# Two-layer transformer with gated FFNs and a four-branch token mixer

A Trainium2 kernel in Tile, and a series of changes to it. Each change is traced through the code, then its result is given.

`run` keeps the eight blocks of `self.x` in SBUF and passes them through `ffn`, `mix` and `ffn` for each of two layers, over 512 tokens split into two halves of 256; the last `mix` and the last `ffn` update only the second half. Most weights arrive through `piece`, which loads 1024 columns on the sync queue and splits them into high and low parts. TensorE multiplies them in the three products of `mm3` and accumulates in PSUM banks drawn by tag. ScalarE and VectorE empty the banks, and `turn` overlaps the end of one stage with the norms and the new `H` of the next, half by half. Background generators for tables, modulations, gates and projections are interleaved by `pace` and `fill`, while Tile derives every wait from the tile accesses and hands out slots per tag.

## The inputs

The reference program's inputs, by name, type and shape:

~~~text
x: float32 [1, 256, 1024]
c: float32 [1, 1024]
ctx: float32 [1, 256, 1024]
c_ctx: float32 [1024]
w_ada: float32 [2, 1024, 9216]
b_ada: float32 [2, 9216]
norm_pre: float32 [2, 3, 1024]
norm_post: float32 [2, 3, 1024]
ffn_w1: float32 [2, 2, 1024, 2816]
ffn_w3: float32 [2, 2, 1024, 2816]
ffn_w2: float32 [2, 2, 2816, 1024]
w_in: float32 [2, 1024, 6496]
s5_lambda_re: float32 [2, 2, 16, 64]
s5_lambda_im: float32 [2, 2, 16, 64]
s5_log_dt: float32 [2, 2, 16]
s5_b_re: float32 [2, 2, 16, 64, 16]
s5_b_im: float32 [2, 2, 16, 64, 16]
s5_c_re: float32 [2, 2, 16, 16, 64]
s5_c_im: float32 [2, 2, 16, 16, 64]
s5_d: float32 [2, 256]
s5_w_glu: float32 [2, 256, 256]
mla_q_norm: float32 [2, 192]
mla_w_uq: float32 [2, 192, 384]
mla_kv_norm: float32 [2, 128]
mla_w_ukv: float32 [2, 128, 512]
hgrn_lb_raw: float32 [2, 2, 256]
hgrn_o_norm: float32 [2, 64]
gqa_q_norm: float32 [2, 64]
gqa_k_norm: float32 [2, 64]
w_branch: float32 [2, 4, 256, 1024]
w_out: float32 [2, 1024, 1024]
~~~

## The kernel

This version passes the check below. Parts that the changes do not touch are left out, as marked.

~~~python
from contextlib import ExitStack
import numpy as np
import concourse.bass as bass
from concourse import mybir
F32 = mybir.dt.float32
F32R = mybir.dt.float32r
I32 = mybir.dt.int32
AF = mybir.ActivationFunctionType
ALU = mybir.AluOpType
AX = mybir.AxisListType
PSUM = bass.MemoryType.PSUM
P = 128
D = 1024
KB = D // P
NTOK = 512
NCTX = 256
DFF = 2816
FB = DFF // P
EPS = 1e-6
DEPTH = 2
CTX_T = (0, NCTX)
LAT_T = (NCTX, NTOK)
ALL_T = (0, NTOK)
O_U, O_CQ, O_CKV, O_KR = 0, 256, 448, 576
O_QC, O_VC, O_FF, O_FB, O_GC = 608, 864, 1120, 1376, 1632
O_QD, O_KD, O_VD, O_GATE = 1888, 2144, 2272, 2400
P_QD, P_VD, P_CQ, P_CKV, P_QC, P_FF, P_FB, P_GC, P_VC, P_U, P_GATE = 0, 3, 4, 6, 7, 9, 11, 13, 15, 17, 19
BACK = 0
FIRST = (P_FF, P_FB, P_QC, P_GC)
HEADS_D = (0, 2, 1, 3)
def w2_block_order():
    two = [(kb, m0 + m) for m0 in range(0, KB - 4, 2) for kb in range(FB) for m in range(2)]
    return two + [(kb, m) for m in range(KB - 4, KB) for kb in range(FB)]
def blocks_of(w):
    r, c = w.shape
    return np.asarray(w).reshape(r // P, P, c // P, P).transpose(0, 2, 1, 3)
def pieces_of(blocks):
    b = np.asarray(blocks)
    n = b.shape[0]
    return np.ascontiguousarray(b.reshape(n // 8, 8, P, P).transpose(0, 2, 1, 3).reshape(n // 8, P, 8 * P))
def col_piece(w, cols):
    return w[:, cols].reshape(KB, P, P).transpose(1, 0, 2).reshape(P, KB * P)
def rope_const(rot_dim):
    n_rows = NCTX // 64
    rows = np.repeat(np.arange(n_rows, dtype=np.float32), 64)
    cols = np.tile(np.arange(64, dtype=np.float32), n_rows)
    half = rot_dim // 2
    q = rot_dim // 4
    inv = (np.float32(10000.0) ** (-np.arange(0, half, 2, dtype=np.float32) / np.float32(half))).astype(np.float32)
    ang = np.concatenate([rows[:, None] * inv] * 2 + [cols[:, None] * inv] * 2, axis=-1).astype(np.float32)
    sign = np.where(np.arange(rot_dim) // q % 2 == 0, np.float32(-1), np.float32(1))
    return np.cos(ang).T.astype(np.float32), (np.sin(ang) * sign).T.astype(np.float32)
def lay_out(inp):
    inp = {k: np.asarray(v) for k, v in inp.items()}
    A = {}
# ... lines 56 to 95 left out
    rope[:, 0], rope[:, 1] = (np.tile(t, (2, 1)) for t in rope_const(64))
# ... lines 97 to 117 left out
    mv[:, :, 3] = np.tile(inp["gqa_q_norm"], (1, 2))
    mv[:, :, 4] = np.tile(inp["gqa_k_norm"], (1, 2))
    mv[:, :, 5] = np.tile(inp["hgrn_o_norm"], (1, 2))
# ... lines 121 to 145 left out
    A["hmask"] = np.tile(hm.transpose(2, 0, 1, 3), (4, 1, 1, 1))
# ... lines 147 to 153 left out
class Kern:
    def __init__(self, ctx, tc, A, out, dbg=None, upto=None):
        self.ctx, self.tc, self.nc, self.A, self.out = ctx, tc, tc.nc, A, out
        self.dbg = dbg or (lambda name, ap: None)
        self.upto = upto
        self.n = 0
        pool = lambda name, bufs, **k: ctx.enter_context(tc.tile_pool(name=name, bufs=bufs, **k))
# ... lines 161 to 168 left out
        self.s5_dram = [{k: self.drp.tile(list(v), F32, name=f"s5{k}{l}") for k, v in sh.items()} for l in range(DEPTH)]
        self.fillers = []
        self.sx = {}
        self.ahead = []
        self.owed = 0.0
        self.mark, self.back = 0, BACK
        self.beside = []
        self.slow = iter(())
        self.helped = (4, 6, 7)
        self.skew, self.early = 5, 8
        self.later = 200
    def nm(self, s):
        self.n += 1
        return f"{s}{self.n}"
    def u(self, name, dt=F32, tag="u"):
        return self.slots[tag].tile([P, 512], dt, tag=tag, name=self.nm(name))
    def ps(self, name, tag="a"):
        return self.banks[tag].tile([P, 512], F32, tag=tag, name=self.nm(name))
    def fill(self, n):
        self.owed += n
        n = int(self.owed)
        self.owed -= n
        tc = self.tc
        now = tc.cur_priority
        tc.cur_priority = max(self.mark, now + self.back)
        while n > 0 and self.fillers:
            try:
                next(self.fillers[0])
                n -= 1
            except StopIteration:
                self.fillers.pop(0)
        self.mark = tc.cur_priority
        tc.cur_priority = now
    def pace(self):
        for st in self.beside:
            st[2] += st[1]
            while st[2] >= 1:
                st[2] -= 1
                next(st[0], None)
    def finish(self):
        for st in self.beside:
            for _ in st[0]:
                pass
        self.beside = []
    def behind(self, gen):
        tc = self.tc
        done, mark = False, 0
        while not done:
            now = tc.cur_priority
            tc.cur_priority = max(mark, now + self.later)
            try:
                next(gen)
            except StopIteration:
                done = True
            mark, tc.cur_priority = tc.cur_priority, now
            yield
    def drain(self, gen=None):
        while self.fillers and (gen is None or gen in self.fillers):
            self.fill(1)
    def rsqrt(self, v, shape, tag):
        nc = self.nc
        s = self.small.tile(shape, I32, tag=tag + "s", name=self.nm("rs"))
        y = self.small.tile(shape, F32, tag=tag + "y", name=self.nm("ry"))
        t = self.small.tile(shape, F32, tag=tag + "t", name=self.nm("rt"))
        nc.vector.tensor_scalar(s, v.bitcast(I32), 1, None, op0=ALU.logical_shift_right)
        nc.vector.tensor_scalar(y.bitcast(I32), s, -1, 0x5F3759DF, op0=ALU.mult, op1=ALU.add)
        for _ in range(3):
            nc.vector.tensor_tensor(t, y, y, op=ALU.mult)
            nc.vector.scalar_tensor_tensor(t, t, -0.5, v, op0=ALU.mult, op1=ALU.mult)
            nc.vector.scalar_tensor_tensor(y, t, 1.5, y, op0=ALU.add, op1=ALU.mult)
        return y
    def stat(self, ps, o, acc, toks):
        a, b = toks
        for j in range((b - a) // P):
            self.nc.tensor.matmul(ps[:, o + j : o + j + 1], acc[:, a + j * P : a + (j + 1) * P], self.ones[:, :1],
                                  start=True, stop=True, skip_group_check=True)
    def cast(self, r, n, rs, o):
        rb = self.ps("rb", "h")
        for j in range(n):
            self.nc.tensor.matmul(rb[:, j * P : (j + 1) * P], r[:, j : j + 1].to_broadcast([P, P]), self.ident,
                                  start=True, stop=True, skip_group_check=True)
        self.nc.scalar.copy(rs[:, o : o + n * P], rb[:, : n * P])
    def split(self, hi, lo, src, scale=1.0):
        if scale == 1.0:
            self.nc.scalar.copy(hi, src)
            self.nc.vector.tensor_tensor(lo, src, hi.bitcast(F32), op=ALU.subtract)
        else:
            self.nc.scalar.activation(hi, src, AF.Copy, scale=scale)
            self.nc.vector.scalar_tensor_tensor(lo, src, scale, hi.bitcast(F32), op0=ALU.mult, op1=ALU.subtract)
    def piece(self, dram):
        raw = self.wraw.tile([P, 1024], F32, tag="raw", name=self.nm("raw"))
        self.nc.sync.dma_start(raw, dram)
        hi = self.wsp.tile([P, 1024], F32R, tag="whi", name=self.nm("whi"))
        lo = self.wsp.tile([P, 1024], F32R, tag="wlo", name=self.nm("wlo"))
        self.split(hi, lo, raw)
        return hi, lo
    def mm3(self, ps, w, x, start, stop):
        (wh, wl), (xh, xl) = w, x
        mm = self.nc.tensor.matmul
        mm(ps, wh, xh, start=start, stop=False, skip_group_check=True)
        mm(ps, wh, xl, start=False, stop=False, skip_group_check=True)
        mm(ps, wl, xh, start=False, stop=stop, skip_group_check=True)
    def setup(self):
        nc, A = self.nc, self.A
        const = lambda name, shape: self.cpool.tile(shape, F32, name=name)
        cT = const("cT", [P, KB, 2])
        nc.sync.dma_start(cT, A["cT"])
        self.cS = const("cS", [P, KB, 32])
        nc.vector.memset(self.cS, 0.0)
        nc.scalar.activation(self.cS[:, :, :2], cT, AF.Silu)
        self.x = [self.u("x", tag="x") for _ in range(KB)]
        for kb in range(KB):
            (nc.scalar if kb % 2 else nc.sync).dma_start(self.x[kb], A["xT"][:, kb])
        cst = const("cst", [P, 2 * P + 4])
        nc.sync.dma_start(cst, A["cst"])
        self.ident, self.ones = cst[:, :P], cst[:, P : 2 * P]
        self.hsel, self.qsel = cst[:, 2 * P : 2 * P + 2], cst[:, 2 * P + 2 :]
        self.mod = [[None] * 9 for _ in range(DEPTH)]
        self.gpre = self.vectors("norm_pre", 24, [0])
    def vectors(self, name, w, layers):
        res = []
        for l in layers:
            t = self.cpool.tile([P, w], F32, name=f"{name}{l}")
            self.nc.sync.dma_start(t, self.A[name][l])
            res.append(t)
        return res
    def lower_bounds(self):
        nc = self.nc
        t = self.cpool.tile([P, 2, DEPTH, 2], F32, name="lbr")
        nc.sync.dma_start(t, self.A["lbr"])
        m = self.cpool.tile([P, 2, 2], F32, name="lbm")
        z = self.cpool.tile([P, 2, 2], F32, name="lbz")
        nc.vector.tensor_tensor(m, t[:, :, 0], t[:, :, 1], op=ALU.max)
        for l in range(DEPTH):
            nc.vector.tensor_tensor(t[:, :, l], t[:, :, l], m, op=ALU.subtract)
        nc.scalar.activation(t, t, AF.Exp)
        nc.vector.tensor_tensor(z, t[:, :, 0], t[:, :, 1], op=ALU.add)
        nc.vector.reciprocal(z, z)
        for l in range(DEPTH):
            nc.vector.tensor_tensor(t[:, :, l], t[:, :, l], z, op=ALU.mult)
        self.lb = self.cpool.tile([P, 2, DEPTH, 2], F32, name="lb")
        self.om = self.cpool.tile([P, 2, DEPTH, 2], F32, name="om")
        nc.vector.tensor_copy(m, t[:, :, 0])
        for l in range(DEPTH):
            if l:
                nc.vector.tensor_tensor(m, m, t[:, :, l], op=ALU.add)
            nc.vector.tensor_tensor(self.lb[:, :, l], m, t[:, :, 0], op=ALU.subtract)
        nc.vector.tensor_scalar(self.lb, self.lb, 0.0, 1.0, op0=ALU.max, op1=ALU.min)
        nc.vector.tensor_scalar(self.om, self.lb, -1.0, 1.0, op0=ALU.mult, op1=ALU.add)
    def ada(self, l, j):
        nc = self.nc
        ps = self.ps("adaps", "f")
        for kb in range(KB):
            raw = self.wraw.tile([P, 1024], F32, tag="raw", name=self.nm("araw"))
# ... lines 323 to 334 left out
        m = self.cpool.tile([P, KB, 2], F32, name=f"mod{l}_{j}")
        src = pt[:, :256].rearrange("p (h q v) -> p q h v", h=2, q=4)
        b = self.small.tile([P, 8], F32, tag="bada", name=self.nm("bada"))
# ... lines 338 to 352 left out
    def halves(self, toks):
        return [(v, t) for v, t in ((0, CTX_T), (1, LAT_T)) if t[0] >= toks[0] and t[1] <= toks[1]]
    def new_h(self):
        return [(self.u("hh", F32R, "h"), self.u("hl", F32R, "h")) for _ in range(KB)]
    def begin(self, lag=2, first=2, spread=3, early=1):
        nc, tc, mark = self.nc, self.tc, 0
        hv = self.halves(ALL_T)
        m = self.mod[0][:2] = [self.cpool.tile([P, KB, 2], F32, name=f"mod0_{j}") for j in range(2)]
        H, ws, banks = self.new_h(), [], []
        def ada(ob):
            ps = self.ps("adaps", "f")
            raw = [self.u("araw", tag="f") for _ in range(4)]
            for i, t in enumerate(raw):
                (nc.scalar if ob >= spread and i % 2 == 0 else nc.sync).dma_start(t, self.A["w_ada0"][ob, :, 512 * i : 512 * i + 512])
            for kb in range(KB):
                q = kb % 4
                nc.tensor.matmul(
                    ps[32 * q : 32 * q + 32, :256], self.cS[:, kb], raw[kb // 2][:, 256 * (kb % 2) : 256 * (kb % 2) + 256],
                    start=kb < 4, stop=kb >= 4, tile_position=(0, 32 * q), skip_group_check=True)
            ev = self.u("adaev")
            nc.vector.tensor_copy(ev[:, :256], ps[:, :256])
            for j in range(2):
                nc.tensor.matmul(ps[:, 256 + 2 * j : 258 + 2 * j], ev[:, j * P : (j + 1) * P], self.qsel,
                                 start=True, stop=True, skip_group_check=True)
            nc.vector.tensor_scalar(m[0][:, ob], ps[:, 256:258], b[:, ob : ob + 1], None, op0=ALU.add)
            nc.vector.tensor_scalar(m[1][:, ob], ps[:, 258:260], b[:, 8 + ob : 9 + ob], 1.0, op0=ALU.add, op1=ALU.add)
            nc.vector.tensor_scalar(m[1][:, ob], m[1][:, ob], self.gpre[0][:, ob : ob + 1], None, op0=ALU.mult)
        def squares():
# ... lines 381 to 388 left out
            t = self.small.tile([P, 4], F32, tag="sx", name=self.nm("sx"))
# ... lines 390 to 395 left out
        b = self.small.tile([P, 16], F32, tag="bada0", name=self.nm("bada"))
# ... lines 397 to 418 left out
        return H, banks
    def pre_block(self, l, s, kb, H, half, rs):
        nc = self.nc
        v, (a, b) = half
# ... lines 423 to 428 left out
        nc.vector.scalar_tensor_tensor(
            hl[:, a:b], t[:, a:b], sh[:, kb, v : v + 1], hh[:, a:b].bitcast(F32), op0=ALU.add, op1=ALU.subtract)
    def post_block(self, l, s, m, ps, toks, nxt, tag="u"):
        nc = self.nc
        a, b = toks
        out = self.post
        gp = self.mod[l][3 * s + 2]
        if m not in out["y"]:
            out["y"][m] = self.u("ay")
        y = out["y"][m]
        for v, (p, q) in self.halves(toks):
            nc.scalar.activation(y[:, p:q], ps[:, p:q], AF.Identity, scale=gp[:, m, v : v + 1])
        def add(k, f):
            new = k not in out
            if new:
                out[k] = self.u("sqa")
            t = out[k] if m == 0 else self.u("sq", tag=tag)
            f(t[:, a:b])
            if m:
                nc.vector.tensor_tensor(out[k][:, a:b], out[k][:, a:b], t[:, a:b], op=ALU.add)
        add("yy", lambda t: nc.scalar.activation(t, ps[:, a:b], AF.Square))
        if nxt:
            add("xa", lambda t: nc.vector.tensor_tensor(t, self.x[m][:, a:b], y[:, a:b], op=ALU.mult))
            add("aa", lambda t: nc.scalar.activation(t, y[:, a:b], AF.Square))
    def norms(self, post, nxt, half):
        nc = self.nc
        v, (a, b) = half
        n = (b - a) // P
        st = self.ps("st", "h")
        for i, k in enumerate(("yy", "aa", "xa")[: 3 if nxt else 1]):
            self.stat(st, i * n, post[k], (a, b))
        t = self.small.tile([P, n], F32, tag=f"sv{n}", name=self.nm("sv"))
        nc.vector.tensor_scalar(t, st[:, :n], 1.0 / D, EPS, op0=ALU.mult, op1=ALU.add)
        r = self.rsqrt(t, [P, n], f"sr{n}")
        rs = self.u("rbs")
        if nxt:
            w = self.small.tile([P, n], F32, tag=f"sx{v}", name=self.nm("sx"))
            nc.vector.tensor_tensor(w, st[:, n : 2 * n], r, op=ALU.mult)
            nc.vector.scalar_tensor_tensor(w, st[:, 2 * n : 3 * n], 2.0, w, op0=ALU.mult, op1=ALU.add)
            nc.vector.tensor_tensor(w, w, r, op=ALU.mult)
            nc.vector.scalar_tensor_tensor(w, w, 1.0 / D, self.sx[v], op0=ALU.mult, op1=ALU.add)
            self.sx[v] = w
            r2 = self.rsqrt(w, [P, n], f"sr{n}")
        self.cast(r, n, rs, 0)
        if nxt:
            self.cast(r2, n, rs, n * P)
        return rs
    def lead(self, post, nxt, H, half, rs, blocks=range(KB)):
        nc = self.nc
        v, (a, b) = half
        w = b - a
        for m in blocks:
            y, x = post["y"][m][:, a:b], self.x[m][:, a:b]
            e = nc.gpsimd if m in self.helped else nc.vector
            e.tensor_tensor(y, y, rs[:, :w], op=ALU.mult)
            e.tensor_tensor(x, x, y, op=ALU.add)
            if nxt:
                self.pre_block(nxt[0], nxt[1], m, H, half, rs[:, w : 2 * w])
    def turn(self, toks, nxt, work, last, ahead=()):
        hv = self.halves(toks)
        H = None
        post = self.post
        held = []
        for i, dram in last:
            held.append((i, self.piece(dram)))
            work(*held[-1], hv[0])
        if nxt:
            H = self.new_h()
        rs = self.norms(post, nxt, hv[0])
        for i, w in held[-4:]:
            work(i, w, hv[1])
        for i, dram in last[:-4]:
            work(i, self.piece(dram), hv[1])
        self.lead(post, nxt, H, hv[0], rs, range(self.early))
        rb = [self.norms(post, nxt, half) for half in hv[1:]]
        self.lead(post, nxt, H, hv[0], rs, range(self.early, KB))
        self.ahead = [self.piece(w) for w in ahead]
        for half in hv[1:]:
            self.lead(post, nxt, H, half, rb.pop(0))
        return H
    def ffn(self, l, f, toks, H, nxt, ahead=(), begun=()):
        nc = self.nc
        a, b = toks
        s = 2 * f
        W = self.A["ffn"][2 * l + f]
        G, p13 = [], dict(enumerate(begun))
        hv = self.halves(toks)
        def up(i, w, rng):
            p, q = rng
            if i not in p13:
                p13[i] = self.ps("h13")
            for kb in range(KB):
                c = slice(kb * P, kb * P + P)
                hh, hl = H[kb]
                self.mm3(p13[i][:, p:q], (w[0][:, c], w[1][:, c]), (hh[:, p:q], hl[:, p:q]), kb == 0, kb == KB - 1)
        def act(m):
            t, gf = self.u("t"), self.u("gf")
            tag = "f" if m < 11 else "u"
            gh, gl = self.u("gh", F32R, tag), self.u("gl", F32R, tag)
            nc.scalar.activation(t[:, a:b], p13[2 * m][:, a:b], AF.Silu)
            nc.vector.tensor_tensor(gf[:, a:b], t[:, a:b], p13[2 * m + 1][:, a:b], op=ALU.mult)
            nc.scalar.copy(gh[:, a:b], gf[:, a:b])
            nc.vector.tensor_tensor(gl[:, a:b], gf[:, a:b], gh[:, a:b].bitcast(F32), op=ALU.subtract)
            G.append((gh, gl))
        NS = 4 if len(hv) > 1 or self.ahead else 0
        if begun:
            for m in range(NS // 2):
                act(m)
        elif NS:
            ws = self.ahead or [self.piece(W[i]) for i in range(NS)]
            self.ahead = []
            for _, rng in hv:
                for i in range(NS):
                    up(i, ws[i], rng)
            for m in range(NS // 2):
                act(m)
        for i in range(NS, 2 * FB):
            w = self.piece(W[i])
            self.pace()
            up(i, w, toks)
            if i % 2:
                act(i // 2)
        order = w2_block_order()
        self.post = {"y": {}}
        NP = len(order) // 8
        NT = NP - (self.skew if len(hv) > 1 else 0)
        ps, done = {}, {}
        def down(i, w, rngs):
            for n, (kb, m) in enumerate(order[8 * i : 8 * i + 8]):
                parts = [t for _, t in hv] if m >= KB - 3 else [toks]
                c = slice(n * P, n * P + P)
                gh, gl = G[kb]
                for p, q in parts:
                    if rngs is not None and (p, q) != rngs:
                        continue
                    k = done.get((m, p), 0)
                    done[m, p] = k + 1
                    if k == 0:
                        ps[m, p] = self.ps("y")
                    self.mm3(ps[m, p][:, p:q], (w[0][:, c], w[1][:, c]), (gh[:, p:q], gl[:, p:q]), k == 0, k == FB - 1)
                    if k == FB - 1:
                        self.post_block(l, s, m, ps[m, p], (p, q), nxt, "u" if rngs == hv[-1][1] else "h")
        for i in range(NT):
            w = self.piece(W[2 * FB + i])
            self.pace()
            down(i, w, None)
        return self.turn(toks, nxt, lambda i, w, half: down(i, w, half[1]), [(i, W[2 * FB + i]) for i in range(NT, NP)], ahead)
    def proj(self, l, idx, H, toks, tag="a", w=None, ps=None, steps=None):
        a, b = toks
        wh, wl = w or self.piece(self.A["win"][l, idx])
        if ps is None:
            ps = self.ps("pj", tag)
        for kb in range(KB):
            c = slice(kb * P, kb * P + P)
            hh, hl = H[kb]
            self.mm3(ps[:, a:b], (wh[:, c], wl[:, c]), (hh[:, a:b], hl[:, a:b]), kb == 0, kb == KB - 1)
            if kb in (2, 5):
                yield
        return ps
    def now(self, gen):
        while True:
            try:
                next(gen)
            except StopIteration as e:
                return e.value
    def proj_tok(self, l, idx, H, pick, tag="a"):
        W = [self.piece(self.A["win"][l, idx + i]) for i in range(2)]
        acc = []
        for b in range(2):
            ps = self.ps("tk", tag)
            for i, (wh, wl) in enumerate(W):
                for j in range(2):
                    o = ps[:, j * 256 : j * 256 + 256]
                    for k in range(4):
                        c = slice(k * 256, k * 256 + 256)
                        hh, hl = H[4 * i + k]
                        x = (pick(hh, 2 * b + j), pick(hl, 2 * b + j))
# ... lines 606 to 609 left out
    def headstat(self, blocks, sel, n, dim, toks, tag):
# ... lines 611 to 623 left out
        v = self.small.tile([P, w], F32, tag=f"sv{tag}", name=self.nm("hv"))
# ... lines 625 to 654 left out
    def attend(self, qs, ks, vs, scale, qtoks, out):
        nc = self.nc
        for j in range(qtoks[0] // P, qtoks[1] // P):
            nk = 2 if j < 2 else 4
            for hh, (q, k, v) in enumerate(zip(qs, ks, vs)):
# ... lines 660 to 662 left out
                m = self.small.tile([P, 4], F32, tag="am", bufs=4, name=self.nm("m"))
# ... lines 664 to 696 left out
    def gqa_proj(self, l, H, qtoks, tag):
        nc = self.nc
        mv = self.mvec[l]
        mask = [(p + 16) % 32 for p in range(32)]
        cos, sin = self.u("cos"), self.u("sin")
        nc.sync.dma_start(cos[:, :NCTX], self.A["rope"][:, 0])
        nc.sync.dma_start(sin[:, :NCTX], self.A["rope"][:, 1])
        qk = []
        for i in range(3):
            toks = qtoks if i < 2 else ALL_T
            a, b = toks
            ps = yield from self.proj(l, P_QD + i, H, toks, tag)
            t, sq = self.u("dq"), self.u("sq")
            nc.scalar.copy(t[:, a:b], ps[:, a:b])
            nc.scalar.activation(sq[:, a:b], ps[:, a:b], AF.Square)
            r = self.headstat([[(sq, P)]], self.hsel, 2, 64, toks, f"d{b-a}")
            rb = self.headcast(r, 0, 2, toks)
            g = mv[:, 3:4] if i < 2 else mv[:, 4:5]
            nc.vector.scalar_tensor_tensor(t[:, a:b], t[:, a:b], g, rb[:, a:b], op0=ALU.mult, op1=ALU.mult)
            self.ropef(t[:, NCTX:], cos[:, :NCTX], sin[:, :NCTX], mask)
            qk.append(t)
            yield
        ps = yield from self.proj(l, P_VD, H, ALL_T, tag)
        vt, V = self.u("vt"), self.u("vd")
        nc.scalar.copy(vt, ps)
        pt = self.ps("vtt", tag)
        for j in range(4):
            c = slice(j * P, (j + 1) * P)
            nc.tensor.transpose(pt[:, c], vt[:, c], self.ident)
        nc.vector.tensor_copy(V, pt)
        return qk, V.rearrange("p (j c) -> p j c", c=P)
    def gqa(self, qk, V, qtoks):
        Y = []
        for i in range(2):
            o = self.ps("od")
            yield from self.attend(
                [qk[i][:64], qk[i][64:]], [qk[2][:64], qk[2][64:]],
                [lambda kb, h=h: V[:, kb, 64 * h : 64 * h + 64] for h in range(2)],
                64 ** -0.5, qtoks, o)
            Y.append(self.keep_y(qtoks, o))
        return Y
    def keep_y(self, qtoks, ps):
        a, b = qtoks
        y = self.u("y")
        self.nc.scalar.copy(y[:, a:b], ps[:, a:b])
        return y
    def mla_proj(self, l, H, qtoks, tag):
        nc = self.nc
        mv = self.mvec[l]
        a, b = qtoks
        def load(dram, rows):
            raw, hi, lo = self.u("mw"), self.u("mwh", F32R), self.u("mwl", F32R)
            n = dram.shape[-1]
            nc.sync.dma_start(raw[:rows, :n], dram)
            self.split(hi[:rows, :n], lo[:rows, :n], raw[:rows, :n])
            return hi, lo
        R = slice(64, 96)
# ... lines 754 to 758 left out
        for i, (rows, toks) in enumerate(((P, qtoks), (96, ALL_T), (P, ALL_T))):
            c, d = toks
            ps = yield from self.proj(l, P_CQ + i, H, toks, tag)
            x, z = self.u("bc"), self.u("bs")
            nc.scalar.copy(x[:rows, c:d], ps[:rows, c:d])
            nc.scalar.activation(z[:rows, c:d], ps[:rows, c:d], AF.Square)
            t.append(x)
# ... lines 766 to 769 left out
        def norm(i, rows, col, r, toks):
            x = t[i]
            c, d = toks
            rb = self.headcast(r, 0, 1, toks)
            nh, nl = self.u("bnh", F32R), self.u("bnl", F32R)
            n = sq[i]
            nc.vector.scalar_tensor_tensor(
                n[:rows, c:d], x[:rows, c:d], mv[:rows, col : col + 1], rb[:rows, c:d], op0=ALU.mult, op1=ALU.mult)
            self.split(nh[:rows, c:d], nl[:rows, c:d], n[:rows, c:d])
            return nh, nl
        rk = self.headstat([[(sq[2], P)]], one, 1, P, ALL_T, "b512")
        nk = norm(2, P, 2, rk, ALL_T)
        yield
        wk = load(self.A["w_ukv"][l], P)
        Q, K, V = [], [], []
        for h in range(4):
            k = self.u("bk")
            pk = self.ps("pk", tag)
            c = slice(64 * h, 64 * h + 64)
            self.mm3(pk[:64], [x[:, c] for x in wk], nk, True, True)
            nc.vector.tensor_copy(k[:64], pk[:64])
            nc.scalar.copy(k[R], t[1][R])
            K.append(k[:96])
            yield
        for i in range(2):
            pv, v = self.ps("pv", tag), self.u("bv")
            for j in range(2):
                c = slice((2 * i + j) * P, (2 * i + j + 1) * P)
                self.mm3(pv[:, 256 * j : 256 * j + 256], [x[:, c] for x in nk], [x[:, 256:] for x in wk], j == 0, j == 1)
            nc.scalar.copy(v, pv)
            V.append(v)
            yield
# ... lines 802 to 804 left out
        wq = [load(self.A["w_uq"][l, :, 0], P), load(self.A["w_uq"][l, :64, 1], 64)]
        for h in range(4):
            q = self.u("bq")
            pq = self.ps("pq", tag)
            c = slice(96 * h, 96 * h + 96)
            self.mm3(pq[:96, a:b], [x[:, c] for x in wq[0]], [x[:, a:b] for x in nq[0]], True, False)
            self.mm3(pq[:96, a:b], [x[:64, c] for x in wq[1]], [x[:64, a:b] for x in nq[1]], False, True)
            nc.scalar.copy(q[:96, a:b], pq[:96, a:b])
            self.ropef(q[R, NCTX:], cos, sin, mask)
            Q.append(q[:96])
            yield
        return Q, K, V
    def mla(self, Q, K, V, qtoks):
        Y = []
        for i in range(2):
            o = self.ps("ob")
            hs = (2 * i, 2 * i + 1)
            val = lambda kb, h: V[kb // 2][:, 256 * (kb % 2) + 64 * h : 256 * (kb % 2) + 64 * h + 64]
            yield from self.attend(
                [Q[h] for h in hs], [K[h] for h in hs],
                [lambda kb, h=h: val(kb, h) for h in hs], 96 ** -0.5, qtoks, o)
            Y.append(self.keep_y(qtoks, o))
        return Y
    def hgrn_values(self, l, H, tag):
        acc = yield from self.proj_tok(l, P_VC, H, lambda h, j: h[:, j * P : (j + 1) * P], tag)
        V = []
        for i in range(2):
            v = self.u("vc")
            self.nc.scalar.copy(v, acc[i])
            V.append(v)
        return V
    def hgrn_proj(self, l, H, i, qtoks, banks, tag="a"):
        nc = self.nc
        act, vec = nc.scalar, nc.vector
        a, b = qtoks
        q, gt = self.u("cq"), {}
        nxt = iter(banks or ())
        def bank(idx, toks):
            if banks is not None:
                return next(nxt)
            return (yield from self.proj(l, idx, H, toks, tag))
        for d in range(2):
            ps = yield from bank((P_FF, P_FB)[d] + i, ALL_T)
            f, kk = self.u("cf"), self.u("ck")
            lb, om = self.lb[:, d, l, i : i + 1], self.om[:, d, l, i : i + 1]
            act.activation(f, ps, AF.Sigmoid)
            act.activation(kk, ps, AF.Sigmoid, scale=-1.0)
            vec.tensor_scalar(f, f, om, lb, op0=ALU.mult, op1=ALU.add)
            vec.tensor_scalar(kk, kk, om, None, op0=ALU.mult)
            gt[d] = (f, kk)
        ps = yield from bank(P_QC + i, qtoks)
        act.copy(q[:, a:b], ps[:, a:b])
        ps = yield from bank(P_GC + i, qtoks)
        g = self.u("cg")
        act.activation(g[:, a:b], ps[:, a:b], AF.Tanh, scale=0.5)
        vec.scalar_tensor_tensor(g[:, a:b], g[:, a:b], 1.0, ps[:, a:b], op0=ALU.add, op1=ALU.mult)
        return q, g, gt
    def hgrn(self, l, i, q, g, gt, V, qtoks):
# ... lines 863 to 870 left out
        S = self.u("cst")
# ... lines 872 to 880 left out
        for d in range(2):
            order = ((0, 1, 2, 3), (1, 0, 3, 2))[d]
            f, kk = gt[d]
            W = self.u("cw")
# ... lines 885 to 891 left out
            et, Q, Kd = self.small.tile([P, 4], F32, tag="et", name=self.nm("et")), self.u("cqd"), self.u("ckd")
# ... lines 893 to 917 left out
            ST = []
# ... lines 919 to 939 left out
            for bs in (64, 32):
# ... lines 941 to 944 left out
                for c in range(c0, 4):
                    for so, to in spots:
                        for hh in range(2):
                            R = rows(hh)
# ... lines 949 to 982 left out
            for hh in range(2):
                for j in range(4):
                    R = slice(32 * j, 32 * j + 32)
# ... lines 986 to 989 left out
        for hh in range(2):
            R = rows(hh)
# ... lines 992 to 1008 left out
    def cmul(self, o, x, y, t, eng=None):
        e = eng or self.nc.vector
        e.tensor_tensor(t[0], x[0], y[0], op=ALU.mult)
        e.tensor_tensor(t[1], x[1], y[1], op=ALU.mult)
        e.tensor_tensor(o[0], t[0], t[1], op=ALU.subtract)
        e.tensor_tensor(t[0], x[0], y[1], op=ALU.mult)
        e.tensor_tensor(t[1], x[1], y[0], op=ALU.mult)
        e.tensor_tensor(o[1], t[0], t[1], op=ALU.add)
# ... lines 1017 to 1041 left out
    def s5_tables(self, l):
# ... lines 1043 to 1045 left out
        def sm(name, w=16):
            i = 0 if used[0] + w <= 512 else 1
            used[i] += w
            return box[i][:, used[i] - w : used[i]]
# ... lines 1050 to 1113 left out
        D = self.s5_dram[l]
        G = {}
        for d in range(2):
            for hf in range(2):
# ... lines 1118 to 1120 left out
                bcv = lambda x: x[:, o].unsqueeze(2).to_broadcast(shp)
                def pwv(rev, lo):
                    w = [p[:, o, lo : lo + 8] for p in pw]
                    return [(x[:, :, ::-1] if rev else x).unsqueeze(3).to_broadcast(shp) for x in w]
# ... lines 1125 to 1143 left out
        for ri in range(2):
# ... lines 1145 to 1147 left out
            for par in range(2):
                R = slice(64 * par, 64 * par + 64)
# ... lines 1150 to 1157 left out
            def mm(o, d, ri, rhs, stop):
                nonlocal first
                nc.tensor.matmul(ps[:32, o : o + rhs.shape[-1]], bd[ri][:, 8 * d + gp], rhs, start=first, stop=stop, skip_group_check=True)
                first = False
# ... lines 1162 to 1216 left out
    def s5_in(self, l, H, tag):
        nc, vec, act, mm = self.nc, self.nc.vector, self.nc.scalar, self.nc.tensor.matmul
        acc = yield from self.proj_tok(l, P_U, H, lambda h, j: h.rearrange("p (c s) -> p s c", s=4)[:, j], "a")
        ut = [self.u("ut"), self.u("ut")]
        for i in range(2):
            for hf in range(2):
                src = acc[i].rearrange("p (s g m) -> p s g m", s=2, m=16)[:, :, 8 * hf : 8 * hf + 8]
                dst = ut[hf].rearrange("p (g s m) -> p s g m", s=4, m=16)[:, 2 * i : 2 * i + 2]
                (act.copy if hf else vec.tensor_copy)(dst, src)
        U = []
        for hf in range(2):
            ps, t = self.ps("us"), self.u("us")
            for g in range(8):
                for a in range(2):
                    mm(ps[64 * a : 64 * a + 64, 64 * g : 64 * g + 64], ut[hf][:, 64 * g : 64 * g + 64], self.ident[:, a::2],
                       start=True, stop=True, tile_position=(0, 64 * a), skip_group_check=True)
            act.copy(t, ps)
            U.append(t)
            yield
        return U
    def s5(self, l, U, qtoks):
        nc, vec, act, mm = self.nc, self.nc.vector, self.nc.scalar, self.nc.tensor.matmul
        D = self.s5_dram[l]
        qa, qb = qtoks
        tt = lambda o, p, q, op: vec.tensor_tensor(o, p, q, op=op)
        def load(src):
            t = self.u("s5l")
            nc.sync.dma_start(t, src)
            return t
        gu = lambda g: U[g // 8][:, 64 * (g % 8) : 64 * (g % 8) + 64]
        XP = {}
        seg = lambda t: t.rearrange("p (a s c) -> p a s c", a=8, s=2)
        for d in range(2):
            E = []
# ... lines 1251 to 1294 left out
        for hf in range(2):
            W = [load(D["W"].rearrange("s m g j -> (s m) (g j)")[:, 1024 * hf + 512 * i : 1024 * hf + 512 * i + 512]) for i in range(2)]
            G = {(d, ri): load(D["G"][d, ri, hf]) for d in range(2) for ri in range(2)}
            po = self.ps("s5o")
            for par in range(2):
                R = slice(64 * par, 64 * par + 64)
# ... lines 1301 to 1334 left out
        X = []
# ... lines 1336 to 1339 left out
        Y = []
# ... lines 1341 to 1349 left out
        return Y
    def gates(self, l, i, G, qtoks):
        a, b = qtoks
        for m in range(KB):
            ps = yield from self.proj(l, P_GATE + 8 * i + m, self.H, qtoks, "f")
            g = self.u("gt", tag="f")
            self.nc.scalar.activation(g[:, a:b], ps[:, a:b], AF.Tanh, scale=0.5)
            G[i].append(g)
            yield
    def merge(self, l, i, Y, scale, G, M, qtoks):
        nc = self.nc
        a, b = qtoks
        X = []
# ... lines 1363 to 1366 left out
        for m in range(KB):
# ... lines 1368 to 1379 left out
            yield
    def lane(self, gen, per):
        while True:
            try:
                next(gen)
            except StopIteration as e:
                return e.value
            self.fill(per)
            next(self.slow, None)
    def mix(self, l, qtoks, H, nxt, more, ahead=()):
        a, b = qtoks
        hv = self.halves(ALL_T)
        self.H = H
        G, M, out = {i: [] for i in range(4)}, {}, {}
        def held(name, gen):
            out[name] = yield from gen
        def put(i, y, scale, nm):
            for n, t in enumerate(y):
                self.dbg(f"{nm}{l}_{n}", t[:, a:b])
            self.fillers.append(self.merge(l, i, y, scale, G, M, qtoks))
        banks = [self.ps("pj") for _ in FIRST]
        ws = self.ahead or [self.piece(self.A["win"][l, i]) for i in FIRST]
        self.ahead = []
        for half in hv:
            for k, w in enumerate(ws):
                if k < 2 or half[1][0] >= a:
                    self.now(self.proj(l, None, H, half[1], w=w, ps=banks[k]))
        hm = self.u("hmask")
        self.nc.sync.dma_start(hm[:, :256], self.A["hmask"].rearrange("p a b c -> p (a b c)"))
        self.hmask = hm[:, :256].rearrange("p (a b c) -> p a b c", a=2, b=4)
        q, g, gt = self.now(self.hgrn_proj(l, H, 0, qtoks, banks))
        V = self.now(self.hgrn_values(l, H, "a"))
        F = self.fillers
        p1, pD = held("C1", self.hgrn_proj(l, H, 1, qtoks, None, "f")), held("D", self.gqa_proj(l, H, qtoks, "f"))
        F += [p1, pD, self.gates(l, 2, G, qtoks), self.gates(l, 3, G, qtoks)]
        r = self.rates[l]
        y0 = self.lane(self.hgrn(l, 0, q, g, gt, V, qtoks), r[0])
        self.drain(p1)
        y1 = self.lane(self.hgrn(l, 1, *out["C1"], V, qtoks), r[1])
        put(2, [y0, y1], 0.5, "yc")
        self.drain(pD)
        pB = held("B", self.mla_proj(l, H, qtoks, "f"))
        F[:0] = [pB]
        self.slow = more
        put(3, self.lane(self.gqa(*out["D"], qtoks), r[2]), 1.0, "yd")
        F += [self.gates(l, 1, G, qtoks)]
        self.drain(pB)
        pU = held("U", self.s5_in(l, H, "f"))
        F[:0] = [pU]
        put(1, self.lane(self.mla(*out["B"], qtoks), r[3]), 1.0, "yb")
        F += [self.gates(l, 0, G, qtoks)]
        self.drain(pU)
        put(0, self.lane(self.s5(l, out["U"], qtoks), r[4]), 0.25, "ya")
        for _ in self.slow:
            pass
        self.drain()
        MS = []
        for m in range(KB):
            hi, lo = self.u("mh", F32R), self.u("ml", F32R)
            self.split(hi[:, a:b], lo[:, a:b], M[m][:, a:b], 0.5)
            MS.append((hi, lo))
        self.post = {"y": {}}
        hv = self.halves(qtoks)
        NT = KB - (self.skew if len(hv) > 1 else 0)
        def outp(m, w, toks, ps):
            p, q = toks
            for kb in range(KB):
                c = slice(kb * P, kb * P + P)
                self.mm3(ps[:, p:q], (w[0][:, c], w[1][:, c]), [x[:, p:q] for x in MS[kb]], kb == 0, kb == KB - 1)
            self.post_block(l, 1, m, ps, toks, nxt, "u" if toks == hv[-1][1] else "h")
        for m in range(NT):
            outp(m, self.piece(self.A["wout"][l, m]), qtoks, self.ps("wo"))
        return self.turn(qtoks, nxt, lambda m, w, half: outp(m, w, half[1], self.ps("wo")),
                         [(m, self.A["wout"][l, m]) for m in range(NT, KB)], ahead)
    def run(self):
        nc = self.nc
        self.setup()
        self.rates = [(1.5, 1.5, 0.7, 0.7, 1), (1.5, 1.5, 1, 1, 1)]
        def ada_all(l, js):
            for j in js:
                yield from self.ada(l, j)
        H, banks = self.begin()
        self.gpre += self.vectors("norm_pre", 24, [1])
        self.gpost = self.vectors("norm_post", 24, range(DEPTH))
        self.mvec = self.vectors("mvec", 8, range(DEPTH))
        self.beside = [[self.behind(self.s5_tables(0)), 0.6, 0], [ada_all(0, range(2, 6)), 0.5, 0]]
        W = self.A["ffn"]
        head = lambda l: [self.A["win"][l, i] for i in FIRST]
        H = self.ffn(0, 0, ALL_T, H, (0, 1), head(0), banks)
        self.finish()
        self.lower_bounds()
        H = self.mix(0, ALL_T, H, (0, 2), ada_all(0, range(6, 9)), [W[1, i] for i in range(4)])
        self.beside = [[self.behind(self.s5_tables(1)), 0.6, 0], [ada_all(1, range(3)), 0.4, 0]]
        H = self.ffn(0, 1, ALL_T, H, (1, 0), [W[2, i] for i in range(4)])
        self.finish()
        self.beside = [[ada_all(1, range(3, 9)), 0.9, 0]]
        H = self.ffn(1, 0, ALL_T, H, (1, 1), head(1))
        self.finish()
        H = self.mix(1, LAT_T, H, (1, 2), iter(()), [W[3, i] for i in range(4)])
        self.ffn(1, 1, LAT_T, H, None)
        for kb in range(KB):
            nc.sync.dma_start(self.out[kb * P : (kb + 1) * P, :], self.x[kb][:, NCTX:])
def build(tc, A, out, dbg=None, upto=None):
    with ExitStack() as ctx:
        Kern(ctx, tc, A, out, dbg, upto).run()
def kernel(**inputs):
    import concourse.bacc as bacc
    import concourse.tile as tile
    from concourse.bass_utils import run_bass_kernel_spmd
    nc = bacc.Bacc("TRN2", target_bir_lowering=False, num_devices=1)
    arrays, aps = {}, {}
    for name, a in lay_out(inputs).items():
        arrays[f"in_{name}_dram"] = a
        aps[name] = nc.dram_tensor(f"in_{name}_dram", a.shape, F32, kind="ExternalInput").ap()
    out = nc.dram_tensor("out_0_dram", (D, NTOK - NCTX), F32, kind="ExternalOutput").ap()
# ... lines 1495 to 1500 left out
~~~

## The check

Each version is built for the chip and then run in the instruction-level simulator with its race detector on. The run must end, and the outputs must be finite and agree with the reference within bounds. A version can fail by a data race (a PSUM bank conflict among them), a semaphore race, a deadlock, NaN or inf, wrong values, a read of memory that it has not written, or a refusal by the build. The simulator fills memory that was never written with NaN and refuses most reads of bytes that still belong to an earlier tile. Tile gives a tile its slot at its first write; tiles of one tag take their slots in the order in which the code first writes them, while other ready work may be reordered; a deadlock over slots is found when the kernel is built.

## Change 1, to the kernel above

~~~diff
--- before.py
+++ after.py
@@ -175,7 +175,7 @@
         self.beside = []
         self.slow = iter(())
         self.helped = (4, 6, 7)
-        self.skew, self.early = 5, 8
+        self.skew = 5
         self.later = 200
     def nm(self, s):
         self.n += 1
@@ -473,11 +473,11 @@
         if nxt:
             self.cast(r2, n, rs, n * P)
         return rs
-    def lead(self, post, nxt, H, half, rs, blocks=range(KB)):
+    def lead(self, post, nxt, H, half, rs):
         nc = self.nc
         v, (a, b) = half
         w = b - a
-        for m in blocks:
+        for m in range(KB):
             y, x = post["y"][m][:, a:b], self.x[m][:, a:b]
             e = nc.gpsimd if m in self.helped else nc.vector
             e.tensor_tensor(y, y, rs[:, :w], op=ALU.mult)
@@ -499,12 +499,10 @@
             work(i, w, hv[1])
         for i, dram in last[:-4]:
             work(i, self.piece(dram), hv[1])
-        self.lead(post, nxt, H, hv[0], rs, range(self.early))
-        rb = [self.norms(post, nxt, half) for half in hv[1:]]
-        self.lead(post, nxt, H, hv[0], rs, range(self.early, KB))
         self.ahead = [self.piece(w) for w in ahead]
+        self.lead(post, nxt, H, hv[0], rs)
         for half in hv[1:]:
-            self.lead(post, nxt, H, half, rb.pop(0))
+            self.lead(post, nxt, H, half, self.norms(post, nxt, half))
         return H
     def ffn(self, l, f, toks, H, nxt, ahead=(), begun=()):
         nc = self.nc
~~~

The change drops `self.early`, loads the `ahead` pieces before the first half's `lead`, and computes the second half's `norms` only after that `lead`. Two things are to be checked: whether the `whi`, `wlo` and `raw` slots for `self.ahead` are released without waiting on the later `lead` or `norms`, and whether the second half's `norms` reads statistics that the first half's `lead` leaves unchanged.

`piece` takes one slot each of `raw`, `whi` and `wlo`. With `self.skew` at 5 and two halves, the tiles in their way are the pieces in `held` and the one loaded from `last[:-4]`. `split` is the last reader of `raw`, and the `mm3` calls inside `work` are the last readers of the other two. All of them stand above the moved line, as do the `post_block` calls that empty their banks. The printed requests of `norms` and `lead`, with the tiles of `H` that `lead` is the first to write, go to `self.small`, tags "u" and "h" and bank tag "h". The second half's `lead` already ran with the four `ahead` pieces held. For slots, the pieces therefore wait on neither function, and neither waits on them.

`self.early` was 8, so `range(self.early)` covered all blocks and `range(self.early, KB)` none. The order of first `lead`, second `norms`, second `lead` is kept. The second `norms` reads columns 256 to 511 of `yy`, `aa` and `xa`, and `self.sx[1]`. The first `lead` multiplies and adds in place only in columns 0 to 255 of `y` and `self.x`. The statistics come from `post_block` calls issued earlier, so they stay intact.

Verdict: it passes the check.

Result: the version passed the check.

## Change 2, to the kernel above

~~~diff
--- before.py
+++ after.py
@@ -175,7 +175,7 @@
         self.beside = []
         self.slow = iter(())
         self.helped = (4, 6, 7)
-        self.skew, self.early = 5, 8
+        self.skew, self.early, self.start = 5, 8, 4
         self.later = 200
     def nm(self, s):
         self.n += 1
@@ -255,13 +255,20 @@
         else:
             self.nc.scalar.activation(hi, src, AF.Copy, scale=scale)
             self.nc.vector.scalar_tensor_tensor(lo, src, scale, hi.bitcast(F32), op0=ALU.mult, op1=ALU.subtract)
-    def piece(self, dram):
+    def piece(self, dram, apart=False):
         raw = self.wraw.tile([P, 1024], F32, tag="raw", name=self.nm("raw"))
         self.nc.sync.dma_start(raw, dram)
+        if apart:
+            hi, lo = (tuple(self.u(n, F32R) for _ in range(2)) for n in ("whi", "wlo"))
+            for i in range(2):
+                self.split(hi[i], lo[i], raw[:, 512 * i : 512 * i + 512])
+            return hi, lo
         hi = self.wsp.tile([P, 1024], F32R, tag="whi", name=self.nm("whi"))
         lo = self.wsp.tile([P, 1024], F32R, tag="wlo", name=self.nm("wlo"))
         self.split(hi, lo, raw)
         return hi, lo
+    def cols(self, w, a, b):
+        return [t[a // 512][:, a % 512 : a % 512 + b - a] if isinstance(t, tuple) else t[:, a:b] for t in w]
     def mm3(self, ps, w, x, start, stop):
         (wh, wl), (xh, xl) = w, x
         mm = self.nc.tensor.matmul
@@ -460,7 +467,7 @@
         t = self.small.tile([P, n], F32, tag=f"sv{n}", name=self.nm("sv"))
         nc.vector.tensor_scalar(t, st[:, :n], 1.0 / D, EPS, op0=ALU.mult, op1=ALU.add)
         r = self.rsqrt(t, [P, n], f"sr{n}")
-        rs = self.u("rbs")
+        rs = self.u("rbs", tag="f")
         if nxt:
             w = self.small.tile([P, n], F32, tag=f"sx{v}", name=self.nm("sx"))
             nc.vector.tensor_tensor(w, st[:, n : 2 * n], r, op=ALU.mult)
@@ -502,7 +509,7 @@
         self.lead(post, nxt, H, hv[0], rs, range(self.early))
         rb = [self.norms(post, nxt, half) for half in hv[1:]]
         self.lead(post, nxt, H, hv[0], rs, range(self.early, KB))
-        self.ahead = [self.piece(w) for w in ahead]
+        self.ahead = [self.piece(w, n >= 4) for n, w in enumerate(ahead)]
         for half in hv[1:]:
             self.lead(post, nxt, H, half, rb.pop(0))
         return H
@@ -516,11 +523,10 @@
         def up(i, w, rng):
             p, q = rng
             if i not in p13:
-                p13[i] = self.ps("h13")
+                p13[i] = self.ps("h13", "f" if 4 <= i < len(ws) else "a")
             for kb in range(KB):
-                c = slice(kb * P, kb * P + P)
                 hh, hl = H[kb]
-                self.mm3(p13[i][:, p:q], (w[0][:, c], w[1][:, c]), (hh[:, p:q], hl[:, p:q]), kb == 0, kb == KB - 1)
+                self.mm3(p13[i][:, p:q], self.cols(w, kb * P, kb * P + P), (hh[:, p:q], hl[:, p:q]), kb == 0, kb == KB - 1)
         def act(m):
             t, gf = self.u("t"), self.u("gf")
             tag = "f" if m < 11 else "u"
@@ -530,19 +536,13 @@
             nc.scalar.copy(gh[:, a:b], gf[:, a:b])
             nc.vector.tensor_tensor(gl[:, a:b], gf[:, a:b], gh[:, a:b].bitcast(F32), op=ALU.subtract)
             G.append((gh, gl))
-        NS = 4 if len(hv) > 1 or self.ahead else 0
-        if begun:
-            for m in range(NS // 2):
-                act(m)
-        elif NS:
-            ws = self.ahead or [self.piece(W[i]) for i in range(NS)]
-            self.ahead = []
-            for _, rng in hv:
-                for i in range(NS):
-                    up(i, ws[i], rng)
-            for m in range(NS // 2):
-                act(m)
-        for i in range(NS, 2 * FB):
+        ws, self.ahead = self.ahead, []
+        for _, rng in hv if ws else ():
+            for i, w in enumerate(ws):
+                up(i, w, rng)
+        for m in range(max(len(ws), len(begun)) // 2):
+            act(m)
+        for i in range(2 * len(G), 2 * FB):
             w = self.piece(W[i])
             self.pace()
             up(i, w, toks)
@@ -567,7 +567,7 @@
                         ps[m, p] = self.ps("y")
                     self.mm3(ps[m, p][:, p:q], (w[0][:, c], w[1][:, c]), (gh[:, p:q], gl[:, p:q]), k == 0, k == FB - 1)
                     if k == FB - 1:
-                        self.post_block(l, s, m, ps[m, p], (p, q), nxt, "u" if rngs == hv[-1][1] else "h")
+                        self.post_block(l, s, m, ps[m, p], (p, q), nxt, "f" if rngs == hv[-1][1] else "h")
         for i in range(NT):
             w = self.piece(W[2 * FB + i])
             self.pace()
@@ -1446,7 +1446,7 @@
             for kb in range(KB):
                 c = slice(kb * P, kb * P + P)
                 self.mm3(ps[:, p:q], (w[0][:, c], w[1][:, c]), [x[:, p:q] for x in MS[kb]], kb == 0, kb == KB - 1)
-            self.post_block(l, 1, m, ps, toks, nxt, "u" if toks == hv[-1][1] else "h")
+            self.post_block(l, 1, m, ps, toks, nxt, "f" if toks == hv[-1][1] else "h")
         for m in range(NT):
             outp(m, self.piece(self.A["wout"][l, m]), qtoks, self.ps("wo"))
         return self.turn(qtoks, nxt, lambda m, w, half: outp(m, w, half[1], self.ps("wo")),
@@ -1468,9 +1468,9 @@
         H = self.ffn(0, 0, ALL_T, H, (0, 1), head(0), banks)
         self.finish()
         self.lower_bounds()
-        H = self.mix(0, ALL_T, H, (0, 2), ada_all(0, range(6, 9)), [W[1, i] for i in range(4)])
+        H = self.mix(0, ALL_T, H, (0, 2), ada_all(0, range(6, 9)), [W[1, i] for i in range(self.start)])
         self.beside = [[self.behind(self.s5_tables(1)), 0.6, 0], [ada_all(1, range(3)), 0.4, 0]]
-        H = self.ffn(0, 1, ALL_T, H, (1, 0), [W[2, i] for i in range(4)])
+        H = self.ffn(0, 1, ALL_T, H, (1, 0), [W[2, i] for i in range(self.start)])
         self.finish()
         self.beside = [[ada_all(1, range(3, 9)), 0.9, 0]]
         H = self.ffn(1, 0, ALL_T, H, (1, 1), head(1))
~~~

The change lets `piece` hold weights as separate 512-column tiles, moves `rbs` and the last half's `sq` to tag "f", and starts `ffn` from `self.ahead` alone. Two things are to be checked: whether tag "f" has slots for `rbs` and `sq` while `gh` and `gl` in `G` hold theirs, and whether `ws`, `begun` and `len(G)` cover every up-projection index once.

`act` gives `G` eleven pairs of tag "f", 22 tiles, all live when `down` begins. `order` has 176 entries, so `turn` gets pieces 17 to 21. On the second half, pieces 18 to 21 come first and finish block 7, which is the last reader of the pairs with `kb` 0 to 3. These matmuls do not read `rbs`, so they may run while it waits for a slot, and the first half's `post_block` calls, with `sq` in "h", empty the banks before them. Eight "f" slots therefore come free. The first `rbs`, three `sq` for each of blocks 7 and 6, and the second `rbs` make eight. In `mix`, `self.drain()` has emitted every `merge` over the `gt` tiles before the first `outp`.

`self.start` is 4 and no `ahead` list has more than four entries, so `n >= 4` and `4 <= i < len(ws)` never hold. In the first `ffn` `self.ahead` is empty, and `begun` yields `len(begun) // 2` entries of `G`. Elsewhere `begun` is empty and four `ws` yield two. The loop from `2 * len(G)` to 43 takes each remaining index once.

Verdict: it passes the check.

Result: the version passed the check.

## Change 3, on top of change 2

~~~diff
--- before.py
+++ after.py
@@ -25,7 +25,6 @@
 O_QC, O_VC, O_FF, O_FB, O_GC = 608, 864, 1120, 1376, 1632
 O_QD, O_KD, O_VD, O_GATE = 1888, 2144, 2272, 2400
 P_QD, P_VD, P_CQ, P_CKV, P_QC, P_FF, P_FB, P_GC, P_VC, P_U, P_GATE = 0, 3, 4, 6, 7, 9, 11, 13, 15, 17, 19
-BACK = 0
 FIRST = (P_FF, P_FB, P_QC, P_GC)
 HEADS_D = (0, 2, 1, 3)
 def w2_block_order():
@@ -171,7 +170,7 @@
         self.sx = {}
         self.ahead = []
         self.owed = 0.0
-        self.mark, self.back = 0, BACK
+        self.soon, self.extra, self.share = [], 0.0, 0.0
         self.beside = []
         self.slow = iter(())
         self.helped = (4, 6, 7)
@@ -186,19 +185,23 @@
         return self.banks[tag].tile([P, 512], F32, tag=tag, name=self.nm(name))
     def fill(self, n):
         self.owed += n
-        n = int(self.owed)
-        self.owed -= n
-        tc = self.tc
-        now = tc.cur_priority
-        tc.cur_priority = max(self.mark, now + self.back)
-        while n > 0 and self.fillers:
+        while self.owed >= 1:
+            self.owed -= 1
+            if self.step(self.soon):
+                self.extra += self.share
+                while self.extra >= 1:
+                    self.extra -= 1
+                    self.step(self.fillers)
+            elif not self.step(self.fillers):
+                self.owed = 0
+    def step(self, lst):
+        while lst:
             try:
-                next(self.fillers[0])
-                n -= 1
+                next(lst[0])
+                return True
             except StopIteration:
-                self.fillers.pop(0)
-        self.mark = tc.cur_priority
-        tc.cur_priority = now
+                lst.pop(0)
+        return False
     def pace(self):
         for st in self.beside:
             st[2] += st[1]
@@ -223,7 +226,7 @@
             mark, tc.cur_priority = tc.cur_priority, now
             yield
     def drain(self, gen=None):
-        while self.fillers and (gen is None or gen in self.fillers):
+        while gen in self.soon if gen else self.soon or self.fillers:
             self.fill(1)
     def rsqrt(self, v, shape, tag):
         nc = self.nc
@@ -719,7 +722,7 @@
         ps = yield from self.proj(l, P_VD, H, ALL_T, tag)
         vt, V = self.u("vt"), self.u("vd")
         nc.scalar.copy(vt, ps)
-        pt = self.ps("vtt", tag)
+        pt = self.ps("vtt", self.opt[l]["vtt"])
         for j in range(4):
             c = slice(j * P, (j + 1) * P)
             nc.tensor.transpose(pt[:, c], vt[:, c], self.ident)
@@ -784,7 +787,7 @@
         Q, K, V = [], [], []
         for h in range(4):
             k = self.u("bk")
-            pk = self.ps("pk", tag)
+            pk = self.ps("pk", self.opt[l]["pk"])
             c = slice(64 * h, 64 * h + 64)
             self.mm3(pk[:64], [x[:, c] for x in wk], nk, True, True)
             nc.vector.tensor_copy(k[:64], pk[:64])
@@ -792,7 +795,7 @@
             K.append(k[:96])
             yield
         for i in range(2):
-            pv, v = self.ps("pv", tag), self.u("bv")
+            pv, v = self.ps("pv", self.opt[l]["pv"]), self.u("bv")
             for j in range(2):
                 c = slice((2 * i + j) * P, (2 * i + j + 1) * P)
                 self.mm3(pv[:, 256 * j : 256 * j + 256], [x[:, c] for x in nk], [x[:, 256:] for x in wk], j == 0, j == 1)
@@ -805,7 +808,7 @@
         wq = [load(self.A["w_uq"][l, :, 0], P), load(self.A["w_uq"][l, :64, 1], 64)]
         for h in range(4):
             q = self.u("bq")
-            pq = self.ps("pq", tag)
+            pq = self.ps("pq", self.opt[l]["pq"])
             c = slice(96 * h, 96 * h + 96)
             self.mm3(pq[:96, a:b], [x[:, c] for x in wq[0]], [x[:, a:b] for x in nq[0]], True, False)
             self.mm3(pq[:96, a:b], [x[:64, c] for x in wq[1]], [x[:64, a:b] for x in nq[1]], False, True)
@@ -1225,7 +1228,7 @@
                 (act.copy if hf else vec.tensor_copy)(dst, src)
         U = []
         for hf in range(2):
-            ps, t = self.ps("us"), self.u("us")
+            ps, t = self.ps("us", self.opt[l]["us"]), self.u("us")
             for g in range(8):
                 for a in range(2):
                     mm(ps[64 * a : 64 * a + 64, 64 * g : 64 * g + 64], ut[hf][:, 64 * g : 64 * g + 64], self.ident[:, a::2],
@@ -1409,23 +1412,24 @@
         self.hmask = hm[:, :256].rearrange("p (a b c) -> p a b c", a=2, b=4)
         q, g, gt = self.now(self.hgrn_proj(l, H, 0, qtoks, banks))
         V = self.now(self.hgrn_values(l, H, "a"))
-        F = self.fillers
+        o = self.opt[l]
+        F, N, r = self.fillers, self.soon, o["rates"]
+        self.share = o["share"]
         p1, pD = held("C1", self.hgrn_proj(l, H, 1, qtoks, None, "f")), held("D", self.gqa_proj(l, H, qtoks, "f"))
-        F += [p1, pD, self.gates(l, 2, G, qtoks), self.gates(l, 3, G, qtoks)]
-        r = self.rates[l]
+        pB, pU = held("B", self.mla_proj(l, H, qtoks, "f")), held("U", self.s5_in(l, H, "f"))
+        N += [p1, pD]
+        F += [self.gates(l, 2, G, qtoks), self.gates(l, 3, G, qtoks)]
         y0 = self.lane(self.hgrn(l, 0, q, g, gt, V, qtoks), r[0])
         self.drain(p1)
         y1 = self.lane(self.hgrn(l, 1, *out["C1"], V, qtoks), r[1])
         put(2, [y0, y1], 0.5, "yc")
         self.drain(pD)
-        pB = held("B", self.mla_proj(l, H, qtoks, "f"))
-        F[:0] = [pB]
+        N.append(pB)
         self.slow = more
         put(3, self.lane(self.gqa(*out["D"], qtoks), r[2]), 1.0, "yd")
         F += [self.gates(l, 1, G, qtoks)]
         self.drain(pB)
-        pU = held("U", self.s5_in(l, H, "f"))
-        F[:0] = [pU]
+        N.append(pU)
         put(1, self.lane(self.mla(*out["B"], qtoks), r[3]), 1.0, "yb")
         F += [self.gates(l, 0, G, qtoks)]
         self.drain(pU)
@@ -1454,7 +1458,10 @@
     def run(self):
         nc = self.nc
         self.setup()
-        self.rates = [(1.5, 1.5, 0.7, 0.7, 1), (1.5, 1.5, 1, 1, 1)]
+        self.opt = [
+            dict(rates=(1.5, 1.5, 0.7, 0.7, 1), share=0, pk="f", pv="f", pq="f", vtt="f", us="a"),
+            dict(rates=(1.5, 1.5, 1, 1, 1), share=0, pk="f", pv="f", pq="f", vtt="f", us="a"),
+        ]
         def ada_all(l, js):
             for j in js:
                 yield from self.ada(l, j)
~~~

The change splits background work into `self.soon` and `self.fillers`, emits it at the current priority, and takes several PSUM tags from `self.opt`. Two things are to be checked: whether `drain` returns only after the awaited generator has filled `out`, and the final one after all `merge` work, and whether the new emission order lets every "f" and "u" tile obtain its slot.

`held` assigns `out[name]` after its `yield from`, and `step` pops a generator only on the `StopIteration` that follows. `drain(gen)` loops while `gen in self.soon`; without an argument it loops on `self.soon or self.fillers`. An awaited generator has therefore filled `out` on return. The last `drain` empties both lists, and in `self.fillers` each `gates` stands ahead of its `merge`.

`share` is 0, so `self.extra` stays 0 and `self.fillers` advances only when `self.soon` is empty. The version it starts from kept `p1` and `pD` at the head of one list and inserted `pB` and `pU` with `F[:0]`, which serves the generators in the same order. When a generator ends, the step passes on to the next one in both. The rates are unchanged; "f" is the `tag` that was passed, and "a" is the default of `ps`. When both lists run dry, `fill` now also drops the fraction below one, so later background steps can come a lane step or two later, still in the same order among themselves.

Each tag hands out slots in code order, so the new priorities alter when ready work runs, not which tile is next in line.

Verdict: it passes the check.

Result: the version passed the check.
